# A change to a kernel

A Trainium2 kernel in raw Bass. Each change is traced through the code before it is run; then its result is given, and at the end why.

## The inputs

From the reference program:

~~~python
D_MODEL = 1024
BATCH = 1
SEQ = 1024
DEPTH = 2
CHUNK = 64
HEAD_DIM = 64
N_HEADS = D_MODEL // HEAD_DIM
A_BLOCK = 128
A_GROUP_CH = 128
A_WIDTH = D_MODEL
A_GROUPS = A_WIDTH // A_GROUP_CH
B_HEADS = N_HEADS
IDX_HEADS = 8
IDX_DIM = 64
TOPK_MAX = 256
Q_BLOCK = 128
C_HEADS = N_HEADS
C_KV_HEADS = N_HEADS // 8
WINDOW = 128
WINDOW_CHUNKS = WINDOW // CHUNK
N_BUCKETS = 32
MAX_DISTANCE = 128
D_FF = 4 * D_MODEL
EPS = 1e-6
N_EVEN = (DEPTH + 1) // 2
N_ODD = DEPTH // 2
EVEN_IN_WIDTHS = (A_WIDTH, A_WIDTH, B_HEADS * HEAD_DIM, HEAD_DIM, HEAD_DIM,
                  IDX_HEADS * IDX_DIM, IDX_DIM, IDX_HEADS)
EVEN_OUT_WIDTH = A_WIDTH + B_HEADS * HEAD_DIM
ODD_IN_WIDTH = C_HEADS * HEAD_DIM + 2 * C_KV_HEADS * HEAD_DIM
kernel_name = "hybrid_streaming_gmlp_dsa_swa_block"
_drawn_inputs = setup_inputs
def setup_inputs(seed: int = 0) -> dict:
    key = jax.random.key(seed)
    ks = jax.random.split(key, 16)
    f32 = jnp.float32
    nrm = lambda k, shape, scale: jax.random.normal(k, shape, f32) * scale
    return {
        "x": nrm(ks[0], (BATCH, SEQ, D_MODEL), 1.0),
        "rel_bias": nrm(ks[1], (N_BUCKETS, N_HEADS), 0.5),
        "norm_g": 1.0 + nrm(ks[2], (DEPTH, 4, D_MODEL), 0.05),
        "ffn_w1": nrm(ks[3], (DEPTH, D_MODEL, D_FF), D_MODEL ** -0.5),
        "ffn_w2": nrm(ks[4], (DEPTH, D_FF, D_MODEL), D_FF ** -0.5),
        "ab_w_in": nrm(ks[5], (N_EVEN, D_MODEL, sum(EVEN_IN_WIDTHS)), D_MODEL ** -0.5),
        "ab_w_out": nrm(ks[6], (N_EVEN, EVEN_OUT_WIDTH, D_MODEL), EVEN_OUT_WIDTH ** -0.5),
        "a_w_s": nrm(ks[7], (N_EVEN, A_GROUPS, A_BLOCK, A_BLOCK), A_BLOCK ** -0.5),
        "a_b_s": 1.0 + nrm(ks[8], (N_EVEN, A_GROUPS, A_BLOCK), 0.01),
        "a_ln_g": 1.0 + nrm(ks[9], (N_EVEN, A_WIDTH), 0.05),
        "a_ln_b": nrm(ks[10], (N_EVEN, A_WIDTH), 0.02),
        "c_w_in": nrm(ks[11], (N_ODD, D_MODEL, ODD_IN_WIDTH), D_MODEL ** -0.5),
        "c_w_out": nrm(ks[12], (N_ODD, C_HEADS * HEAD_DIM, D_MODEL), (C_HEADS * HEAD_DIM) ** -0.5),
        "c_sinks": nrm(ks[13], (N_ODD, C_HEADS), 1.0),
    }
def setup_inputs(seed=0):
    import zlib
    import numpy as np
    out = dict(_drawn_inputs(seed))
    spreads = {}
    factors = {}
    for name, (base, spread) in spreads.items():
        noise = np.random.default_rng([zlib.crc32(name.encode()), seed]).standard_normal(out[name].shape)
        drawn = base * np.exp(spread * noise) if base else spread * noise
        out[name] = __import__('jax').numpy.asarray(drawn.astype(out[name].dtype))
    for name, factor in factors.items():
        out[name] = (out[name] * factor).astype(out[name].dtype)
    return out
~~~

## The kernel

This version passes the check below. Parts that the changes do not touch are left out, as marked.

~~~python
import math
import numpy as np
import concourse.bass as bass
from concourse import mybir
F32 = mybir.dt.float32
F32R = mybir.dt.float32r
ALU = mybir.AluOpType
ACT = mybir.ActivationFunctionType
P = 128
T = 1024
D = 1024
FF = 4 * D
HD = 64
HEADS = 16
IDX_HEADS = 8
TOPK = 256
CHUNK = 64
NB = T // P
KT = D // P
GROUPS = 8
HG = 4
# ... lines 22 to 30 left out
FAR = 1.0e38
# ... lines 32 to 34 left out
T_U = T_Q + 8
T_O0 = T_U + 8
T_F0 = T_O0 + 16
T_P1 = T_F0 + 64
T_O1 = T_P1 + 10
T_F1 = T_O1 + 8
T_END = T_F1 + 64
LOOK = 3
# ... lines 43 to 48 left out
A_F0 = A_N1 + 16
A_N2 = A_F0 + 64
A_P1 = A_N2 + 16
A_SM1 = A_P1 + 20
A_N3 = A_SM1 + 2
A_F1 = A_N3 + 16
# ... lines 55 to 63 stand in the diff
SCORES = [(b + e, h) for b in range(2, NB, 2) for h in range(IDX_HEADS) for e in range(2)]
KEYS0 = [b + 1 for b in range(NB)]
KEYS1 = [min(2, b + 1) for b in range(NB)]
C_TOT0 = HG * sum(KEYS0)
# ... lines 68 to 73 stand in the diff
            c_in, c_out, sinks, ident_c, onehot_c, out):
    def at(name, shape, dt, off):
        return nc.alloc_sbuf_tensor_at(name, shape, dt, offset=BASE_KB + off)
    K = 1024
# ... lines 78 to 85 left out
    ident = const("ident", [P, P])
# ... lines 87 to 111 left out
    nsink = const("neg_sinks", [P, HEADS])
# ... lines 113 to 116 left out
    whl = at("w_split", [P, 4, 2, 1024], F32R, 24 * K)
    XT0 = 56 * K
    D0 = 120 * K
# ... lines 120 to 123 left out
    acc = at("acc", [P, NB, D], F32, D0 + 32 * K)
# ... lines 125 to 148 left out
    ls = at("logits", [P, 2, 4, T], F32, XT0)
# ... lines 150 to 154 left out
    pT = at("probs_T", [P, 4, 2, 512], F32R, D0 + 30 * K)
    rec = at("rec_den", [HD, 2, 512], F32, D0 + 26 * K)
    osb = at("attn_out", [HD, 2, 512], F32, D0 + 48 * K)
    ohl = at("attn_out_split", [HD, 2, 2, 512], F32R, D0 + 52 * K)
    bsraw = at("b_s_rows", [33, T], F32, D0 + 74 * K)
    qst1 = at("q_tile1", [P, 4, 4, P], F32R, XT0 + 48 * K)
    q2eo1 = at("q_split1", [P, 2, 2, 512], F32R, D0 + 20 * K)
# ... lines 162 to 173 stand in the diff
    cat_heads = catd.rearrange("k (e d) l t -> d (k e) l t", d=HD)
    def S(name):
        return nc.alloc_semaphore(name)
    passed = {nc.vector.engine: S("passed_v"), nc.gpsimd.engine: S("passed_p"), nc.tensor.engine: S("passed_t")}
    w_raw = [S(f"w_raw{i}") for i in range(4)]
    w_hi, w_lo = S("w_hi"), S("w_lo")
    a_full, a_free = S("a_full"), S("a_free")
    b_full, b_free = S("b_full"), S("b_free")
# ... lines 182 to 187 left out
    h_st = S("h_st")
# ... lines 189 to 197 left out
    q_sp = [S("q_spill0"), S("q_spill1")]
# ... lines 199 to 201 left out
    ao_f, ao_hi, ao_lo, ao_sp = S("ao_f"), S("ao_hi"), S("ao_lo"), S("ao_spill")
# ... lines 203 to 206 left out
    qs_ld = [S(f"qs_ld{i}") for i in range(4)]
    l_full, l_free = S("l_full"), S("l_free")
    mb_ok, far_ok, p_ok = S("mb_ok"), S("far_min_ok"), S("p_ok")
    bm_ok = S("bias_masked")
    ri_ok = S("ri_ok")
    c_full, c_free, c_hi, pv_done = S("c_full"), S("c_free"), S("c_hi"), S("pv_done")
    oh_ok, ol_ok = S("oh_ok"), S("ol_ok")
# ... lines 214 to 219 stand in the diff
        return A_NORM[s] + 8 + 12 * th + j
    def trans_pos(s, th, kt):
        return A_NORM[s] + 12 * th + kt
    def tile_done(n):
        for s, t0 in ((0, 0), (1, T_F0), (2, T_P1), (3, T_F1)):
# ... lines 225 to 232 left out
        if n < T_Q:
            return b_full, B_AV + 8 * ((n - T_AV) // 2 + 1)
        if n < T_U:
# ... lines 236 to 250 stand in the diff
        eng.sem_inc(passed[eng.engine], 1)
    def split_hi(act, n0, i=0, steps=(8, 32)):
        if n0 >= T_END:
            return
        act.wait_ge(w_raw[n0 % 4], 16 * (n0 // 4 + 1) + 32 * i)
        if n0 >= 4:
            sem, count = tile_done(n0 - 4)
            act.wait_ge(sem, count + i * (steps[0] if sem is a_full else steps[1]))
        nc.scalar.activation(whl[:, n0 % 4, 0, :], wraw[:, n0 % 4, :], ACT.Copy).then_inc(w_hi, 1)
    def split_lo(pool, n0, i=0):
        if n0 >= T_END:
            return
        pool.wait_ge(w_hi, n0 + 1 + 8 * i)
        nc.gpsimd.tensor_tensor(whl[:, n0 % 4, 1, :], wraw[:, n0 % 4, :],
                                whl[:, n0 % 4, 0, :].bitcast(F32), ALU.subtract).then_inc(w_lo, 1)
# ... lines 266 to 269 left out
    def load_tile(sp, n0, src, i=0):
        if n0 >= 4:
            sp.wait_ge(w_lo, n0 - 3 + 8 * i)
        dst = wraw[:, n0 % 4, :]
        if len(src.shape) == 3:
            dst = dst.rearrange("p (k m) -> p k m", k=KT)
        sp.dma_start(dst, src).then_inc(w_raw[n0 % 4], 16)
    def tile_src(n):
        if n < T_AV:
            c = [COL_K, COL_IQ, COL_IQ + 128, COL_IQ + 256, COL_IQ + 384, COL_IKW][n]
            return inv[:, :, c:c + P]
        if n < T_Q:
            return inv[:, :, COL_V + P * (n - T_AV):COL_V + P * (n - T_AV + 1)]
        if n < T_U:
            return inv[:, :, COL_Q + P * (n - T_Q):COL_Q + P * (n - T_Q + 1)]
        if n < T_O0:
            return inv[:, :, COL_U + P * (n - T_U):COL_U + P * (n - T_U + 1)]
        if n < T_F0:
            return w_out[P * (n - T_O0):P * (n - T_O0 + 1), :]
        if T_P1 <= n < T_O1:
            c = ([8, 9] + list(range(8)))[n - T_P1] * P
            return cinv[:, :, c:c + P]
        if T_O1 <= n < T_F1:
            return c_out[P * (n - T_O1):P * (n - T_O1 + 1), :]
        lay, j = (0, n - T_F0) if n < T_P1 else (1, n - T_F1)
        assert j < 4
        return w1v[lay, :, :, j * P:(j + 1) * P]
    FIRST = [0, T_F0, T_P1, T_F1]
    def mm(out_ap, stat, mov, start, stop):
        return nc.tensor.matmul(out_ap, stat, mov, start=start, stop=stop)
    def project_tile(pe, n0, na0, i=0, m0=0):
# ... lines 301 to 304 left out
    def project_half(n0, f, th, m0=0):
        s = n0 % 4
        o = ps[0:P - m0, f % 4, :]
        for kt in range(KT):
# ... lines 309 to 327 left out
    def down_chunk(pe, n0, nb0, units, i=0):
        pe.wait_ge(w_lo, n0 + 2 + 8 * i)
        for t in range(NB):
            for half in range(2):
                f = nb0 + 2 * t + half
                pe.wait_ge(b_free, f - 3 + 32 * i)
                o = ps[:, 4 + f % 4, :]
                for j in range(2):
                    sh = hid[:, units[j], 0, t * P:(t + 1) * P]
                    sl = hid[:, units[j], 1, t * P:(t + 1) * P]
                    wh = whl[:, (n0 + j) % 4, 0, half * 512:(half + 1) * 512]
                    wl = whl[:, (n0 + j) % 4, 1, half * 512:(half + 1) * 512]
                    mm(o, sh, wh, j == 0, False)
                    mm(o, sh, wl, False, False)
                    last = mm(o, sl, wh, False, j == 1)
                last.then_inc(b_full, 1)
    def down_unit(n0, f, t, half, j, start, stop):
        o = ps[:, 4 + f % 4, :]
        sh = hid[:, j, 0, t * P:(t + 1) * P]
        sl = hid[:, j, 1, t * P:(t + 1) * P]
        wh = whl[:, (n0 + j) % 4, 0, half * 512:(half + 1) * 512]
        wl = whl[:, (n0 + j) % 4, 1, half * 512:(half + 1) * 512]
# ... lines 350 to 352 left out
    def down_last(pe, n0, s, units_ready):
        nb0 = B_DONE[s] - 16
# ... lines 355 to 390 left out
    def transpose_xn(pe, s, th, k0, k1):
        pe.wait_ge(n_x, 8 * s + 4 * (th + 1))
        for kt in range(k0, k1):
# ... lines 394 to 396 left out
            for j in range(4):
                last = nc.tensor.transpose(ps[:, f % 4, j * P:(j + 1) * P],
                                           xn[:, th, kt, j * P:(j + 1) * P], ident[:])
            last.then_inc(a_full, 1)
    def looped(eng, n, body, peel):
        if n - peel > 0:
            with eng.Fori(0, n - peel, 1) as i:
# ... lines 404 to 411 stand in the diff
        for b in range(NB):
            cst.append(c)
            pos.append(q)
            c += keys[b]
            q += 2 if layer else keys[b]
        return keys + keys[0:1], cst + [c], pos, c, q
    def c_user(layer, b, st, ring):
        keys, cst, pos, ctot, ptot = attn(layer)
        seq = []
        for it in (-1, 0):
# ... lines 422 to 448 left out
    def sp_norm(sp, s):
        if s == 1:
            sp.wait_ge(vl_f, GROUPS)
        else:
            sp.wait_ge(n_h, 8 * (s - 1))
            sp.wait_ge(h_st, 128 * (s - 1))
        row = norm_g[(s - 1) // 2, 1 + 2 * ((s - 1) % 2), :]
        sp.dma_start(gb[:], bcast(row, 1024)).then_inc(gb_ld, 16)
        if s % 2 == 0:
            sp.wait_ge(f_lo, CREDIT + 32 * s)
        src = x if s == 1 else hd
        def load_h(t):
            sp.dma_start(hres[:, t % 4, :], src[t * P:(t + 1) * P, :]).then_inc(h_ld[t], 16)
        for t in range(4):
            load_h(t)
        for t in range(NB):
# ... lines 465 to 468 left out
            sp.dma_start(dst[t * P:(t + 1) * P, :], acc[:, t, :]).then_inc(h_st, 16)
    def bcast(row, n):
# ... lines 471 to 493 stand in the diff
    def sp_ffn(sp, lay, L):
        def body(i):
            for j in range(8):
                if j < 4:
                    load_tile(sp, L["tf"] + 4 + j, w2[lay][bass.ds(i * 512 + j * P, P), :], i)
                elif not isinstance(i, int):
                    load_tile(sp, L["tf"] + 4 + j, w1v[lay, :, :, bass.ds(i * 512 + 512 + (j - 4) * P, P)], i)
                elif L["tf"] == T_F0:
                    load_tile(sp, T_P1 + j - 4, tile_src(T_P1 + j - 4))
        looped(sp, 8, body, 1)
    def load_units(sp, c):
# ... lines 505 to 515 stand in the diff
        def load_gain(g):
            sl = gb[:, 256 * (g % 4):256 * (g % 4) + 256]
            sp.dma_start(sl[:, 0:P], bcast(ln_g[g * P:(g + 1) * P], P)).then_inc(lg_ld[g % 4], 16)
            sp.dma_start(sl[:, P:2 * P], bcast(ln_b[g * P:(g + 1) * P], P)).then_inc(lg_ld[g % 4], 16)
# ... lines 520 to 587 left out
    def pool_program(pool):
# ... lines 589 to 606 left out
        def gains(g):
            vg = gv[:, :, g * P:(g + 1) * P]
            sl = gb[:, 256 * (g % 4):256 * (g % 4) + 256]
# ... lines 610 to 623 left out
        for g in range(GROUPS):
# ... lines 625 to 628 left out
            if g == 0:
                for s in range(2):
                    pool.wait_ge(q_sp[s], 512)
# ... lines 632 to 637 left out
            if g + 3 < GROUPS:
                gains(g + 3)
            pool.wait_ge(b_free, B_SV + 2 * (g + 1))
# ... lines 641 to 646 stand in the diff
        pool_ffn(pool, LAYERS[0])
        pool_norm(pool, 2)
        for n in range(T_P1, T_O1):
            split_lo(pool, n + LOOK)
# ... lines 651 to 660 left out
            if n == T_P1 + 6:
                pool.wait_ge(at_ld, 32)
# ... lines 663 to 668 stand in the diff
        pool_ffn(pool, LAYERS[1])
    def pool_attn(pool, layer):
        g0 = 32 * layer
        keys = attn(layer)[0]
        if layer:
            for s in range(2):
                pool.wait_ge(q_sp[s], 1024)
            pool.wait_ge(l_free, CREDIT + l_base(1) - 1)
        else:
# ... lines 678 to 683 stand in the diff
            end = mask_off(bb) + (bb + 1) * P
            m = masks[:, end - wn:end]
            if b >= 2:
                pool.wait_ge(l_free, CREDIT + l_base(layer) + l_logits(b - 2, 3) + 1 + STEP_L * i)
                own_wait(pool)
            nc.gpsimd.tensor_tensor(mb[:, b % 2, :, 0:wn], bias[:, bass.ds(4 * (i + b // NB), 4), 2 * P - wn:2 * P],
                                    m.unsqueeze(1).to_broadcast([P, 4, wn]), ALU.add).then_inc(mb_ok, 1)
        def body(i, last_step=False):
            for b in range(NB):
                g = g0 + b
                if layer == 0:
                    more = b + 2 < NB or not last_step
                    if more:
# ... lines 697 to 718 stand in the diff
            for j in range(8):
                split_lo(pool, L["tf"] + j + LOOK, i)
        for j in range(8 - LOOK):
            split_lo(pool, L["tf"] + 56 + j + LOOK)
    def act_program(act):
# ... lines 724 to 729 left out
        def squares(src, ss, t):
            nc.scalar.activation(junk[:], src, ACT.Square, scale=0.5 * D ** -0.5, accum_out=ss[:, t:t + 1]).then_inc(n_jk, 1)
            jk[0] += 1
            act.wait_ge(n_jk, jk[0])
        def square_a(t, s):
            act.wait_ge(b_free, B_DONE[s] - 16 + 2 * t + 2)
# ... lines 736 to 745 left out
        def scale(t, s):
            act.wait_ge(n_rb, 4 * (s - 1) + t // 2 + 1)
            nc.scalar.activation(xn[:, 0, :, t * P:(t + 1) * P], acc[:, t, :].rearrange("p (k m) -> p k m", k=KT), ACT.Copy,
                                 scale=rsb[:, t:t + 1]).then_inc(n_x, 1)
        def xn_high(s, th, k0, k1):
            for kt in range(k0, k1):
                f = trans_pos(s, th, kt)
                act.wait_ge(a_full, f + 1)
                nc.scalar.activation(xt[:, th, 0, kt, :], ps[:, f % 4, :], ACT.Identity,
                                     scale=gcol[:, s, kt:kt + 1]).then_inc(a_hi, 1)
# ... lines 756 to 889 left out
        for g in range(GROUPS):
# ... lines 891 to 901 left out
            if g == 0:
# ... lines 903 to 905 left out
                nc.scalar.activation(bs2[32:33, :], bsraw[32:33, :], ACT.Copy).then_inc(bs_hi, 1)
                act.wait_ge(bsr_ok, 2)
            for h in range(2):
                f = B_SV + 2 * g + h
                act.wait_ge(b_full, f + 1)
                nc.scalar.activation(svs[:, h * 512:(h + 1) * 512], ps[:, 4 + f % 4, :], ACT.Copy).then_inc(b_free, 1)
            act.wait_ge(ao_f, g + 1)
            act.wait_ge(a_free, A_U + 2 * g + 2)
# ... lines 914 to 919 stand in the diff
        act_ffn(act, LAYERS[0])
        norm(2)
        act.wait_ge(h_st, 256)
        def evac_p1(k, th, f):
# ... lines 924 to 931 left out
            elif k == 1:
                act.wait_ge(a_free, f)
                nc.scalar.activation(vT1[:, cs], b, ACT.Copy).then_inc(a_free, 1)
            else:
                fq = 2 * (k - 2) + th
                s = fq % 2
                if fq >= 2:
                    act.wait_ge(q_sp[s], 512 + 64 * (fq // 2))
                nc.scalar.activation(q2eo1[:, s, 0, :], b, ACT.Copy, scale=-HD ** -0.5).then_inc(a_hi, 1)
# ... lines 941 to 951 left out
        for k in range(2):
            f = A_SM1 + k
            act.wait_ge(a_full, f + 1)
            for kv in range(2):
# ... lines 956 to 961 stand in the diff
        act_ffn(act, LAYERS[1])
        norm_end(4)
    def act_attn(act, layer, c0):
        g0 = 32 * layer
# ... lines 966 to 975 stand in the diff
            w = keys[b] * P
# ... lines 977 to 983 stand in the diff
                                 bias=nmx[:, s, j:j + 1], accum_out=rsum[:, s, j:j + 1]).then_inc(p_ok, 1)
        def body(i, last_step=False):
            for b in range(NB):
                g = g0 + b
                more = b + 1 < NB or not last_step
                todo = list(range(4)) if more else []
                for st in range(keys[b]):
                    c = c0 + cst[b] + st
# ... lines 992 to 1005 stand in the diff
                    load_q(b + 5, i)
                elif more and not (last_step and b + 5 >= NB):
                    load_q(b + 5 - NB, i + 1)
# ... lines 1009 to 1023 stand in the diff
        def relu_square(f, k, j, th, i=0):
            s = k % 2
            act.wait_ge(a_full, f + 1 + 8 * i)
            act.wait_ge(f_lo, CREDIT + k - 1 + 8 * i)
# ... lines 1028 to 1031 left out
        def body(i, last_step=False):
            for j in range(8):
                if not last_step or j < 8 - LOOK:
                    split_hi(act, L["tf"] + 8 + j + LOOK, i)
                if j < 4:
                    for th in range(2):
                        f = L["af"] + 8 + 2 * j + th
                        k = L["f0"] + 8 + 2 * j + th
                        relu_square(f, k, j, th, i)
                        act.wait_ge(b_full, L["bf"] + 16 * (j // 2 + 1) + 32 * i)
                        square_hid(k, j, th)
# ... lines 1043 to 1045 left out
        for kt in range(KT):
            f = trans_pos(sn, 1, kt)
            act.wait_ge(a_full, f + 1)
            nc.scalar.activation(xt[:, 1, 0, kt, :], ps[:, f % 4, :], ACT.Identity,
                                 scale=gcol[:, sn, kt:kt + 1]).then_inc(a_hi, 1)
# ... lines 1051 to 1059 left out
    def dve_program(dve):
# ... lines 1061 to 1300 left out
        dve_ffn(dve, LAYERS[1], xn_low)
        last_chunk_and_norm(4)
    def dve_attn(dve, layer, c0):
# ... lines 1304 to 1309 stand in the diff
            wn = min(2, bb + 1) * P
            s = b % 2
            n = base_l + l_logits(b, j)
            d = 2 * (n % 2)
            src = ps[:, d:d + 2, :].rearrange("p a n -> p (a n)")
            dve.wait_ge(l_full, n + 1 + STEP_L * i)
            if j == 0:
                dve.wait_ge(l_free, CREDIT + n + STEP_L * i)
                if b:
                    dve.wait_ge(c_full, CREDIT + c0 + cst[b] - keys[b - 1] + i * ctot)
                else:
                    dve.wait_ge(c_full, CREDIT + c0)
                if layer:
                    dve.wait_ge(bm_ok, i + b // NB + 1)
                else:
                    dve.wait_ge(mb_ok, g0 + b + 1 + 8 * i)
            own_wait(dve)
# ... lines 1327 to 1334 stand in the diff
                return
            so_far = FAR
            if w > wn:
                nc.vector.tensor_tensor_reduce(out=ls[:, s, j, 0:w - wn], in0=src[:, 0:w - wn],
                                               in1=masks[:, mask_off(bb):mask_off(bb) + w - wn],
                                               scale=1.0, scalar=FAR, op0=ALU.add, op1=ALU.min,
                                               accum_out=mx[:, s, j:j + 1]).then_inc(far_ok, 1)
                dve.wait_ge(far_ok, 4 * (b - 2) + j + 1 + 4 * (NB - 2) * i)
                own_wait(dve)
                so_far = mx[:, s, j:j + 1]
            nc.vector.tensor_tensor_reduce(out=ls[:, s, j, w - wn:w], in0=src[:, w - wn:w],
# ... lines 1346 to 1351 stand in the diff
        def body(i, last_step=False):
# ... lines 1353 to 1358 stand in the diff
                    q = pos[b] + st
# ... lines 1360 to 1399 stand in the diff
    def dve_ffn(dve, L, xn_low):
        sn = L["stage"]
        def square_low(f, k, j, th, i=0):
            s = k % 2
            dve.wait_ge(a_free, f + 1 + 8 * i)
            dve.wait_ge(f_lo, CREDIT + k - 1 + 8 * i)
            nc.vector.tensor_tensor(sq2[:, s, :], rl2[:, s, :], rl2[:, s, :], ALU.mult).then_inc(f_sq, 1)
# ... lines 1407 to 1411 left out
        def body(i, chunks=2):
            for j in range(4):
                for th in range(2):
                    square_low(L["af"] + 8 + 2 * j + th, L["f0"] + 8 + 2 * j + th, j, th, i)
            for c in range(chunks):
                for t in range(NB):
                    acc_tile(dve, L["bf"] + 32 + 16 * c, t, i)
# ... lines 1419 to 1426 left out
                acc_tile(dve, L["bf"] + 16 * c, t, 0, first=c == 0)
# ... lines 1428 to 1430 left out
    def pe_program(pe):
# ... lines 1432 to 1467 left out
        for cp in range(4):
# ... lines 1469 to 1471 left out
            for t in range(NB):
# ... lines 1473 to 1476 left out
                for kt in range(KT):
# ... lines 1478 to 1480 left out
                    wl = whl[:, s:s + 2, 1, kt * P:(kt + 1) * P]
# ... lines 1482 to 1523 left out
    def qk(stat, kk, w, d, first=0):
        for c in range(0, w, 512):
# ... lines 1526 to 1528 left out
            last = mm(o, stat, kk[:, 1, first + c:first + c + n], False, True)
        return last
    def pe_attn(pe, layer, c0):
        g0 = 32 * layer
# ... lines 1533 to 1538 stand in the diff
        def kv_of(i):
            return (k2b[:, i // 2], v2b[:, i // 2]) if layer else (k2, v2)
        def logits(i, b, j):
            bb = b % NB
            w = keys[b] * P
            n = base_l + l_logits(b, j)
            if j == 0:
                pe.wait_ge(qs_ld[b % 4], 16 * (b // 4 + 1) + 32 * (i + 4 * layer))
# ... lines 1547 to 1552 stand in the diff
            pe.wait_ge(ri_ok, g0 + b + 1 + 8 * i)
            own_wait(pe)
# ... lines 1555 to 1558 left out
        def values(i, b, st):
            g = g0 + b
            c = c0 + cst[b] + st
            q = pos[b] + st
            kt = b + 1 - keys[b] + st
# ... lines 1564 to 1587 stand in the diff
                    if st:
# ... lines 1589 to 1614 stand in the diff
            for c in range(2):
                pe.wait_ge(f_lo, CREDIT + L["f0"] + 8 + 4 * (c + 1) + 8 * i)
                down_chunk(pe, L["tf"] + 12 + 2 * c, L["bf"] + 32 + 16 * c, (2 * c, 2 * c + 1), i)
        def up(i):
            for j in range(4):
                project_tile(pe, L["tf"] + 8 + j, L["af"] + 8 + 2 * j, i)
        project_first(pe, L["stage"])
        for c in range(2):
            pe.wait_ge(f_lo, CREDIT + L["f0"] + 6 + 2 * c)
# ... lines 1624 to 1628 left out
        down_last(pe, L["tf"] + 60, L["stage"] + 1,
                  lambda half: pe.wait_ge(f_lo, CREDIT + L["f0"] + 56 + 4 * (half + 1)))
# ... lines 1631 to 1689 left out
~~~

## The check

Each version is built for the chip and then run in the instruction-level simulator with its race detector on. The run must end, and the outputs must be finite and agree with the reference within bounds. A version can fail by a data race, a semaphore race, a deadlock, NaN or inf, wrong values, a read of memory that it has not written, or a refusal by the build. The simulator fills memory that was never written with NaN and refuses most reads of bytes that still belong to an earlier tile.

## Change 1, to the kernel above

~~~diff
--- before.py
+++ after.py
@@ -55,9 +55,9 @@
 B_AV = 0
 B_SV = B_AV + 32
 B_O0 = B_SV + 16
-B_F0 = B_O0 + 112
+B_F0 = B_O0 + 48
 B_O1 = B_F0 + 240
-B_F1 = B_O1 + 48
+B_F1 = B_O1 + 16
 B_END = B_F1 + 240
 A_NORM = [A_N0, A_N1, A_N2, A_N3]
 B_DONE = [0, B_F0, B_O1, B_F1, B_END]
@@ -68,6 +68,21 @@
 EXP_LAG = [1, 1]
 LEAD = [1, 1]
 CREDIT = 8
+def fill_steps(layer):
+    steps, k = {}, 32 * layer
+    for i in range(HG):
+        for b in range(NB):
+            if layer:
+                n = 1 if 2 * NB < i * NB + b else 0
+            else:
+                n = 0 if b == 0 else 1 if b < 5 else 2
+                if k == 16 * (i // 2 + 1):
+                    n = 0
+            steps[i, b] = list(range(k, k + n))
+            k += n
+    return steps
+FILL = [fill_steps(0), fill_steps(1)]
+FILL_TAIL = [range(32, 32), range(47, 48)]
 def mask_off(b):
     return P * (b * (b + 1) // 2)
 def program(nc, x, rel_bias, norm_g, gain_cols, w1, w2, w_in, w_out, w_s, b_s, ln_g, ln_b,
@@ -162,12 +177,24 @@
     k2b = at("k_split1", [P, 2, 2, T], F32R, D0)
     v2b = at("v_split1", [P, 2, 2, NB, HD], F32R, XT0 + 56 * K)
     vT1 = at("v_T1", [P, T], F32, D0 + 16 * K)
+    logits1 = at("logits1", [P, 2, 4, 264], F32, XT0)
+    exps1 = at("exps1", [P, 2, 4, 264], F32, XT0 + 8448)
+    pT1 = at("probs_T1", [P, 4, 2, 512], F32R, XT0 + 17 * K)
+    osb1 = at("attn_out1", [HD, 2, 512], F32, XT0 + 33 * K)
+    ohl1 = at("attn_out_split1", [HD, 2, 2, 512], F32R, XT0 + 37 * K)
+    rec1 = at("rec_den1", [HD, 2, 512], F32, D0 + 28 * K)
+    fu0 = at("unit_tile", [P, 2, 4, 2, P], F32R, D0 + 68 * K)
+    fu1 = at("unit_tile1", [P, 2, 4, 2, P], F32R, D0 + 20 * K)
+    part = at("part_sum", [P, 2, 512], F32, D0 + 76 * K)
+    first_part = at("first_part", [P, 2, 512], F32, D0 + 80 * K)
+    half_sum = at("half_sum", [P, 4, D], F32, D0 + 68 * K)
     bias1 = at("bias1", [P, HEADS, 2 * P], F32, D0 + 64 * K)
     mask1 = at("mask1", [P, 2 * P], F32, D0 + 84 * K)
     ps = nc.alloc_psum_tensor("ps", [P, 8, 512], F32)
     hd = nc.dram_tensor("h_scratch", (T, D), F32, kind="Internal").ap()
     q2d = nc.dram_tensor("q_scratch", (HG * NB, P, 4, P), F32, kind="Internal").ap()
     catd = nc.dram_tensor("cat_scratch", (16, P, 2, T), F32, kind="Internal").ap()
+    od = nc.dram_tensor("o_scratch", (T, D), F32, kind="Internal").ap()
     k2d = nc.dram_tensor("k_scratch", (P, 2, T), F32, kind="Internal").ap()
     vd = nc.dram_tensor("v_scratch", (P, 2, NB, HD), F32, kind="Internal").ap()
     lined = nc.dram_tensor("line_scratch", (2, HEADS, P, REL_SPAN), F32, kind="Internal").ap()
@@ -214,6 +241,11 @@
     o_ok = S("o_ok")
     o_sp = [S("o_spill0"), S("o_spill1")]
     u_done = S("unit_done")
+    fu_ld = [S("fill_unit_ld0"), S("fill_unit_ld1")]
+    fo_full, fo_free = S("fill_full"), S("fill_free")
+    fo_sp = [S("fill_spill0"), S("fill_spill1")]
+    fp_ld = [S("first_part_ld0"), S("first_part_ld1")]
+    od_ld = [S(f"half_sum_ld{t}") for t in range(NB)]
     cat_ld = [S("cat_ld0"), S("cat_ld1")]
     f_sq, f_hi, f_lo = S("f_sq"), S("f_hi"), S("f_lo")
     def first_pos(s, j, th):
@@ -236,15 +268,17 @@
             return a_full, A_Q + 2 * (n - T_Q + 1)
         if n < T_O0:
             return a_full, A_U + 2 * (n - T_U + 1)
+        if n < T_O0 + 8:
+            return fo_full, 16 * ((n - T_O0) // 4 + 1)
         if n < T_F0:
-            return b_full, B_O0 + 16 * ((n - T_O0) // 2 + 1)
+            return b_full, B_O0 + 16 * ((n - T_O0 - 8) // 2 + 1)
         if n < T_P1:
             i, j = divmod(n - T_F0, 8)
             return (a_full, A_F0 + 8 * i + 2 * (j + 1)) if j < 4 else (b_full, B_F0 + 32 * i + 16 * ((j - 4) // 2 + 1))
         if n < T_O1:
             return a_full, A_P1 + 2 * (n - T_P1 + 1)
         if n < T_F1:
-            return b_full, B_O1 + 16 * ((n - T_O1) // 2 + 1)
+            return fo_full, 48
         i, j = divmod(n - T_F1, 8)
         return (a_full, A_F1 + 8 * i + 2 * (j + 1)) if j < 4 else (b_full, B_F1 + 32 * i + 16 * ((j - 4) // 2 + 1))
     def own_wait(eng):
@@ -404,8 +438,8 @@
                 body(i)
         for i in range(n - peel, n):
             body(i)
-    LAYERS = [dict(tf=T_F0, af=A_F0, bf=B_F0, to=T_O0, bo=B_O0, chunks=8, stage=1, f0=0),
-              dict(tf=T_F1, af=A_F1, bf=B_F1, to=T_O1, bo=B_O1, chunks=4, stage=3, f0=64)]
+    LAYERS = [dict(tf=T_F0, af=A_F0, bf=B_F0, to=T_O0, bo=B_O0, first=4, chunks=8, stage=1, f0=0),
+              dict(tf=T_F1, af=A_F1, bf=B_F1, to=T_O1, bo=B_O1, first=2, chunks=4, stage=3, f0=64)]
     def attn(layer):
         keys = KEYS1 if layer else KEYS0
         cst, pos, c, q = [], [], 0, 0
@@ -471,23 +505,64 @@
         return bass.AP(row.tensor, row.offset, [[0, P], [1, n]])
     def sp_attn(sp, layer):
         g0 = 32 * layer
-        def body(i, last_step=False):
+        out_split = ohl1 if layer else ohl
+        units = fu1 if layer else fu0
+        def fill_units(u):
+            grp, t = (0, u - 16) if layer else divmod(u, 8)
+            for l in range(2):
+                sp.dma_start(units[:, u % 2, :, l, :].bitcast(F32),
+                             catd[4 * grp:4 * grp + 4, :, l, t * P:(t + 1) * P].rearrange("k p t -> p k t")).then_inc(fu_ld[u % 2], 16)
+        def od_tile(k):
+            t, half = divmod(k % 16, 2)
+            return od[t * P:(t + 1) * P, half * 512:(half + 1) * 512]
+        def after_fill(k):
+            sp.wait_ge(fo_free, k + 1)
+            u = k // 2
+            if k % 2 and u + 2 < (24 if layer else 16):
+                fill_units(u + 2)
+            if layer:
+                return
+            sp.dma_start(od_tile(k), part[:, k % 2, :]).then_inc(fo_sp[k % 2], 16)
+            if 16 <= k + 2 < 32:
+                sp.wait_ge(fo_sp[k % 2], 16 * ((k + 2 - 16) // 2 + 1))
+                sp.dma_start(first_part[:, k % 2, :], od_tile(k + 2)).then_inc(fp_ld[k % 2], 16)
+        def spill(i, b):
+            sp.wait_ge(ol_ok, CREDIT + g0 + 8 * i + b + 1)
+            first = (2 * i if layer else 2 * i + 8) * 2
+            for l in range(2):
+                sp.dma_start(cat_heads[:, first:first + 4, l, b * P:(b + 1) * P],
+                             out_split[:, b % 2, l, :].bitcast(F32).rearrange("p (j t) -> p j t", j=4)).then_inc(o_sp[b % 2], 16)
+        if layer == 0:
+            sp.wait_ge(ao_sp, 16 * GROUPS)
+            fill_units(0)
+            fill_units(1)
+        for i in range(HG):
             for b in range(NB):
-                if last_step and b == NB - 2:
+                if layer and (i, b) == (2, 0):
+                    for e in range(2):
+                        sp.wait_ge(q_sp[e], 1024)
+                        sp.wait_ge(o_sp[e], 16 + 512 + 256)
+                    fill_units(16)
+                    fill_units(17)
+                if (i, b) == (HG - 1, NB - 2):
                     sp.wait_ge(l_free, CREDIT + l_base(layer) + l_logits(NB - 1, 3) + 1 + STEP_L * i)
-                    for e in range(2 if layer else 0):
-                        sp.wait_ge(o_sp[e], 16 + 512 + 128)
-                    load_units(sp, 0)
-                spill(i, b, i, g0 + b)
-        def spill(i, b, hg, g):
-            sp.wait_ge(ol_ok, CREDIT + g + 1 + 8 * i)
-            first = (2 * hg if layer else 2 * hg + 8) * 2
-            for l in range(2):
-                sp.dma_start(cat_heads[:, bass.ds(first, 4), l, b * P:(b + 1) * P],
-                             ohl[:, b % 2, l, :].bitcast(F32).rearrange("p (j t) -> p j t", j=4)).then_inc(o_sp[b % 2], 16)
-        with sp.Fori(0, HG - 1, 1) as i:
-            body(i)
-        body(HG - 1, True)
+                    for e in range(2):
+                        sp.wait_ge(o_sp[e], 16 + 512 + 384 if layer else 16 + 128)
+                    load_units(sp, 2 if layer else 4)
+                spill(i, b)
+                for k in FILL[layer][i, b]:
+                    after_fill(k)
+                if (i, b) == (0, 1):
+                    for n in range(4, 8):
+                        load_tile(sp, (T_O1 if layer else T_O0) + n, tile_src((T_O1 if layer else T_O0) + n))
+                if not layer and (i, b) == (2, 1):
+                    for n in range(T_O0 + 8, T_O0 + 12):
+                        load_tile(sp, n, tile_src(n))
+                if not layer and (i, b) == (HG - 1, NB - 2):
+                    for e in range(2):
+                        sp.wait_ge(fo_sp[e], 16 * 16)
+                    for t in range(4):
+                        sp.dma_start(half_sum[:, t, :], od[t * P:(t + 1) * P, :]).then_inc(od_ld[t], 16)
     def toeplitz(l, h, n):
         return bass.AP(lined.tensor, (l * HEADS + h) * P * REL_SPAN + P - 1,
                        [[REL_SPAN - 1, P], [P * REL_SPAN, n], [1, 2 * P]])
@@ -505,11 +580,17 @@
         sp.dma_start(hid[:, 2 * (c % 2):2 * (c % 2) + 2].bitcast(F32).rearrange("p k l t -> p k (l t)"),
                      catd[2 * c:2 * c + 2].rearrange("k p l t -> p k (l t)")).then_inc(cat_ld[c % 2], 16)
     def sp_out(sp, L):
-        for c in range(L["chunks"]):
-            if c >= 2:
-                sp.wait_ge(b_full, L["bo"] + 16 * (c - 1))
-            if c:
+        first = L["first"]
+        if first == 2:
+            sp.wait_ge(fo_free, 48)
+        for c in range(first, L["chunks"]):
+            if c >= first + 2:
+                sp.wait_ge(b_full, L["bo"] + 16 * (c - first - 1))
+            if c > first:
                 load_units(sp, c)
+            if c == first and first == 4:
+                for t in range(4, NB):
+                    sp.dma_start(acc[:, t, :], od[t * P:(t + 1) * P, :]).then_inc(od_ld[t], 16)
             for n in (L["to"] + 2 * c + 4, L["to"] + 2 * c + 5):
                 load_tile(sp, n, tile_src(n))
     def sp_program(sp):
@@ -641,6 +722,7 @@
             nc.gpsimd.tensor_tensor(gu[:], svs[:], gu[:], ALU.mult).then_inc(ao_f, 1)
             pool.wait_ge(ao_hi, g + 1)
             nc.gpsimd.tensor_tensor(aohl[:, 1], gu[:], aohl[:, 0].bitcast(F32), ALU.subtract).then_inc(ao_lo, 1)
+        split_lo(pool, T_O0 + 3)
         pool_attn(pool, 0)
         pool_out(pool, LAYERS[0])
         pool_norm(pool, 1)
@@ -663,6 +745,7 @@
                 for hg in range(HG):
                     rows = bias1[:, 4 * hg:4 * hg + 4, :]
                     nc.gpsimd.tensor_tensor(rows, rows, mask1[:].unsqueeze(1).to_broadcast([P, 4, 2 * P]), ALU.add).then_inc(bm_ok, 1)
+        split_lo(pool, T_O1 + 3)
         pool_attn(pool, 1)
         pool_out(pool, LAYERS[1])
         pool_norm(pool, 3)
@@ -678,6 +761,7 @@
             pool.wait_ge(at_ld0, 16)
             pool.wait_ge(ao_sp, 16 * GROUPS)
             pool.wait_ge(mask_ok, 2)
+        out, out_split = (osb1, ohl1) if layer else (osb, ohl)
         def mask_bias(i, b):
             bb = b % NB
             wn = min(2, bb + 1) * P
@@ -697,22 +781,25 @@
                         mask_bias(i, b + 2)
                     pool.wait_ge(mb_ok, g0 + (b + 3 if more else NB) + 8 * i)
                 pool.wait_ge(oh_ok, g + 1 + 8 * i)
-                nc.gpsimd.tensor_tensor(ohl[:, b % 2, 1, :], osb[:, b % 2, :], ohl[:, b % 2, 0, :].bitcast(F32),
+                nc.gpsimd.tensor_tensor(out_split[:, b % 2, 1, :], out[:, b % 2, :], out_split[:, b % 2, 0, :].bitcast(F32),
                                         ALU.subtract).then_inc(ol_ok, 1)
                 pool.wait_ge(ol_ok, CREDIT + g + 1 + 8 * i)
+                if not layer and i % 2 and b >= NB - 2:
+                    n = T_O0 + 4 * (i // 2 + 1) + 2 * (b - NB + 2)
+                    split_lo(pool, n)
+                    split_lo(pool, n + 1)
         if layer == 0:
             mask_bias(0, 0)
             mask_bias(0, 1)
             pool.wait_ge(mask_ok, 8)
             pool.wait_ge(at_ld, 16)
-        with pool.Fori(0, HG - 1, 1) as i:
-            body(i)
-        body(HG - 1, True)
+        for i in range(HG):
+            body(i, i == HG - 1)
     def pool_norm(pool, s):
         for j in range(LOOK):
             split_lo(pool, FIRST[s] + j)
     def pool_out(pool, L):
-        for n in range(L["to"] + LOOK, L["tf"]):
+        for n in range(L["tf"] - 4, L["tf"]):
             split_lo(pool, n)
     def pool_ffn(pool, L):
         with pool.Fori(0, 7, 1) as i:
@@ -914,6 +1001,7 @@
             if g:
                 act.wait_ge(ao_sp, 16 * g)
             nc.scalar.activation(aohl[:, 0], gu[:], ACT.Copy).then_inc(ao_hi, 1)
+        split_hi(act, T_O0 + 3)
         act_attn(act, 0, 0)
         act_out(act, LAYERS[0])
         norm(1)
@@ -956,6 +1044,7 @@
                 last = nc.scalar.activation(v2b[:, kv, 0, 4 * k:4 * k + 4, :],
                                             ps[:, f % 4, :].rearrange("p (b e d) -> p b e d", b=4, e=2)[:, :, kv, :], ACT.Copy)
             last.then_inc(a_hi, 1)
+        split_hi(act, T_O1 + 3)
         act_attn(act, 1, C_TOT0)
         act_out(act, LAYERS[1])
         norm(3)
@@ -966,10 +1055,12 @@
         base_l = l_base(layer)
         keys, cst, pos, ctot, ptot = attn(layer)
         qt = qst1 if layer else qst
+        probs, den = (pT1, rec1) if layer else (pT, rec)
+        out, out_split = (osb1, ohl1) if layer else (osb, ohl)
         for s_ in range(2):
             act.wait_ge(q_sp[s_], 512 * (layer + 1))
         def load_q(b, hg):
-            act.dma_start(qt[:, b % 4].bitcast(F32), q2d[bass.ds(hg * NB + b, 1)].rearrange("a p j t -> p (a j) t")).then_inc(qs_ld[b % 4], 16)
+            act.dma_start(qt[:, b % 4].bitcast(F32), q2d[hg * NB + b]).then_inc(qs_ld[b % 4], 16)
         for b in range(4):
             load_q(b, 0)
         def exps(i, b, j):
@@ -977,7 +1068,7 @@
             s = b % 2
             act.wait_ge(l_free, CREDIT + base_l + l_logits(b, j) + 1 + STEP_L * i)
             if layer:
-                nc.scalar.activation(ls[:, s, j, 6 * P - w:6 * P + 1], ls[:, s, j, 2 * P - w:2 * P + 1], ACT.Exp, scale=-1.0,
+                nc.scalar.activation(exps1[:, s, j, 2 * P - w:2 * P + 1], logits1[:, s, j, 2 * P - w:2 * P + 1], ACT.Exp, scale=-1.0,
                                      bias=nmx[:, s, j:j + 1], accum_out=rsum[:, s, j:j + 1]).then_inc(p_ok, 1)
                 return
             nc.scalar.activation(ls[:, s, j, 0:w], ls[:, s, j, 0:w], ACT.Exp, scale=-1.0,
@@ -992,14 +1083,14 @@
                     q = pos[b] + st
                     act.wait_ge(c_full, CREDIT + c + 1 + i * ctot)
                     act.wait_ge(pv_done, CREDIT + c0 + c_user(layer, b, st, 4) + 1 + i * ctot)
-                    nc.scalar.activation(pT[:, q % 4, 0, :], ps[:, 4 + q % 2, :], ACT.Copy).then_inc(c_hi, 1)
+                    nc.scalar.activation(probs[:, q % 4, 0, :], ps[:, 4 + q % 2, :], ACT.Copy).then_inc(c_hi, 1)
                     if todo and st >= EXP_LAG[layer]:
                         exps(i, b + 1, todo.pop(0))
                 n = base_l + l_dens(b, last_step)
                 act.wait_ge(l_full, n + 1 + STEP_L * i)
                 act.wait_ge(l_free, CREDIT + n + STEP_L * i)
                 act.wait_ge(o_ok, CREDIT + g - 1 + 8 * i)
-                nc.scalar.activation(rec[:, b % 2, :], ps[0:HD, 2 * (n % 2), :], ACT.Copy).then_inc(l_free, 1)
+                nc.scalar.activation(den[:, b % 2, :], ps[0:HD, 2 * (n % 2), :], ACT.Copy).then_inc(l_free, 1)
                 for j in todo:
                     exps(i, b + 1, j)
                 if b + 5 < NB:
@@ -1009,15 +1100,18 @@
                 act.wait_ge(o_ok, CREDIT + g + 1 + 8 * i)
                 sp_c = 16 + (b // 2) * 32 + 128 * (i + 4 * layer)
                 act.wait_ge(o_sp[b % 2], sp_c)
-                nc.scalar.activation(ohl[:, b % 2, 0, :], osb[:, b % 2, :], ACT.Copy).then_inc(oh_ok, 1)
+                nc.scalar.activation(out_split[:, b % 2, 0, :], out[:, b % 2, :], ACT.Copy).then_inc(oh_ok, 1)
+                if not layer and i % 2 and b >= NB - 2:
+                    n = T_O0 + 4 * (i // 2 + 1) + 2 * (b - NB + 2)
+                    split_hi(act, n)
+                    split_hi(act, n + 1)
         for j in range(4):
             exps(0, 0, j)
         load_q(4, 0)
-        with act.Fori(0, HG - 1, 1) as i:
-            body(i)
-        body(HG - 1, True)
+        for i in range(HG):
+            body(i, i == HG - 1)
     def act_out(act, L):
-        for n in range(L["to"] + LOOK, L["tf"]):
+        for n in range(L["tf"] - 4, L["tf"]):
             split_hi(act, n)
     def act_ffn(act, L):
         sn = L["stage"]
@@ -1304,6 +1398,7 @@
         g0 = 32 * layer
         base_l = l_base(layer)
         keys, cst, pos, ctot, ptot = attn(layer)
+        probs, den, out = (pT1, rec1, osb1) if layer else (pT, rec, osb)
         def logits(i, b, j):
             bb = b % NB
             w = keys[b] * P
@@ -1327,8 +1422,8 @@
             if layer:
                 head = 4 * (i + b // NB) + j
                 if j == 0 and bb < 2:
-                    nc.vector.tensor_copy(ls[:, s, :, 2 * P], nsink[:, head:head + 4])
-                nc.vector.tensor_tensor_reduce(out=ls[:, s, j, 2 * P - w:2 * P], in0=src[:, 0:w],
+                    nc.vector.tensor_copy(logits1[:, s, :, 2 * P], nsink[:, head:head + 4])
+                nc.vector.tensor_tensor_reduce(out=logits1[:, s, j, 2 * P - w:2 * P], in0=src[:, 0:w],
                                                in1=bias1[:, head, 2 * P - w:2 * P],
                                                scale=1.0, scalar=nsink[:, head:head + 1], op0=ALU.add, op1=ALU.min,
                                                accum_out=nmx[:, s, j:j + 1]).then_inc(l_free, 1)
@@ -1346,6 +1441,19 @@
                                            in1=mb[:, s, j, 0:wn],
                                            scale=1.0, scalar=so_far, op0=ALU.add, op1=ALU.min,
                                            accum_out=nmx[:, s, j:j + 1]).then_inc(l_free, 1)
+        def take_fill(k):
+            dve.wait_ge(fo_full, k + 1)
+            t, half = divmod(k % 16, 2)
+            if layer:
+                nc.vector.tensor_copy(acc[:, t, half * 512:(half + 1) * 512], ps[:, 7, :]).then_inc(fo_free, 1)
+                return
+            if k >= 2:
+                dve.wait_ge(fo_sp[k % 2], 16 * (k // 2))
+            if k < 16:
+                nc.vector.tensor_copy(part[:, k % 2, :], ps[:, 7, :]).then_inc(fo_free, 1)
+                return
+            dve.wait_ge(fp_ld[k % 2], 16 * ((k - 16) // 2 + 1))
+            nc.vector.tensor_tensor(part[:, k % 2, :], ps[:, 7, :], first_part[:, k % 2, :], ALU.add).then_inc(fo_free, 1)
         def denominators(i, b):
             dve.wait_ge(p_ok, 4 * (g0 + b) + 4 + 32 * i)
             nc.vector.reciprocal(rinv[:, b % 2, :], rsum[:, b % 2, :]).then_inc(ri_ok, 1)
@@ -1353,6 +1461,7 @@
             for b in range(NB):
                 g = g0 + b
                 s = b % 2
+                fills = FILL[layer][i, b]
                 todo = list(range(4)) if b + 1 < NB or not last_step else []
                 for st in range(keys[b]):
                     c = c0 + cst[b] + st
@@ -1360,40 +1469,51 @@
                     if todo:
                         logits(i, b + 1, todo.pop(0))
                     dve.wait_ge(c_hi, c + 1 + i * ctot)
-                    nc.vector.tensor_tensor(pT[:, q % 4, 1, :], ps[:, 4 + q % 2, :], pT[:, q % 4, 0, :].bitcast(F32),
+                    nc.vector.tensor_tensor(probs[:, q % 4, 1, :], ps[:, 4 + q % 2, :], probs[:, q % 4, 0, :].bitcast(F32),
                                             ALU.subtract).then_inc(c_free, 1)
                     if st == 0:
                         denominators(i, b)
+                    if st == 2 and len(fills) == 2:
+                        take_fill(fills[0])
                 for j in todo:
                     logits(i, b + 1, j)
+                if fills:
+                    take_fill(fills[-1])
                 dve.wait_ge(pv_done, CREDIT + c0 + cst[b] + keys[b] + i * ctot)
                 dve.wait_ge(l_free, CREDIT + base_l + l_dens(b, last_step) + 1 + STEP_L * i)
                 dve.wait_ge(ol_ok, CREDIT + g - 1 + 8 * i)
-                nc.vector.tensor_tensor(osb[:, s, :], ps[0:HD, 6 + s, :], rec[:, s, :], ALU.mult).then_inc(o_ok, 1)
+                nc.vector.tensor_tensor(out[:, s, :], ps[0:HD, 6, :], den[:, s, :], ALU.mult).then_inc(o_ok, 1)
         for j in range(4):
             logits(0, 0, j)
         dve.wait_ge(l_free, CREDIT + base_l + l_logits(0, 3) + 1)
         dve.sem_inc(l_free, 1)
-        if layer == 0:
-            with dve.Fori(0, HG - 1, 1) as i:
-                body(i)
-        else:
-            for i in range(HG - 1):
-                body(i)
-        body(HG - 1, True)
+        if layer:
+            dve.wait_ge(h_st, 256)
+        for i in range(HG):
+            body(i, i == HG - 1)
+        for k in FILL_TAIL[layer]:
+            take_fill(k)
     def dve_out(dve, L):
-        dve.wait_ge(o_sp[0], 16 + (512 if L["chunks"] == 8 else 1024))
-        dve.wait_ge(o_sp[1], 16 + (512 if L["chunks"] == 8 else 1024))
-        for c in range(L["chunks"] - 2):
+        if L["first"] == 2:
+            dve.wait_ge(fo_free, 48)
+            return
+        dve.wait_ge(o_sp[0], 16 + 512)
+        dve.wait_ge(o_sp[1], 16 + 512)
+        for c in range(2):
             for t in range(NB):
-                acc_tile(dve, L["bo"] + 16 * c, t, 0, first=c == 0)
-    def acc_tile(dve, nb0, t, i, first=False):
+                if c == 0:
+                    dve.wait_ge(od_ld[t], 16)
+                acc_tile(dve, L["bo"] + 16 * c, t, 0, other=half_sum if c == 0 and t < 4 else None)
+    def acc_tile(dve, nb0, t, i, first=False, other=None):
         for half in range(2):
             f = nb0 + 2 * t + half
             a = acc[:, t, half * 512:(half + 1) * 512]
             dve.wait_ge(b_full, f + 1 + 32 * i)
             if first:
                 nc.vector.tensor_copy(a, ps[:, 4 + f % 4, :]).then_inc(b_free, 1)
+                continue
+            if other is not None:
+                nc.vector.tensor_tensor(a, ps[:, 4 + f % 4, :], other[:, t, half * 512:(half + 1) * 512], ALU.add).then_inc(b_free, 1)
                 continue
             dve.wait_ge(b_free, f - 15 + 32 * i)
             nc.vector.tensor_tensor(a, a, ps[:, 4 + f % 4, :], ALU.add).then_inc(b_free, 1)
@@ -1533,6 +1653,8 @@
         base_l = l_base(layer)
         keys, cst, pos, ctot, ptot = attn(layer)
         qt = qst1 if layer else qst
+        probs = pT1 if layer else pT
+        units = fu1 if layer else fu0
         if layer == 0:
             pe.wait_ge(o_sp[0], 16)
             pe.wait_ge(o_sp[1], 16)
@@ -1547,6 +1669,35 @@
             pe.wait_ge(l_free, CREDIT + n - 1 + STEP_L * i)
             kk = kv_of(i + b // NB if layer else 0)[0]
             qk(qt[:, b % 4, j, :], kk, w, n % 2, (bb + 1) * P - w).then_inc(l_full, 1)
+        def fill(k, j0, j1):
+            n0 = T_O1 if layer else T_O0 + 4 * (k // 16)
+            u = k // 2
+            half = k % 2
+            if j0 == 0:
+                pe.wait_ge(w_lo, n0 + 4)
+                pe.wait_ge(fu_ld[u % 2], 32 * (u // 2 + 1))
+                pe.wait_ge(fo_free, k)
+                own_wait(pe)
+            for j in range(j0, j1):
+                sh = units[:, u % 2, j, 0, :]
+                sl = units[:, u % 2, j, 1, :]
+                wh = whl[:, (n0 + j) % 4, 0, half * 512:(half + 1) * 512]
+                wl = whl[:, (n0 + j) % 4, 1, half * 512:(half + 1) * 512]
+                mm(ps[:, 7, :], sh, wh, j == 0, False)
+                mm(ps[:, 7, :], sh, wl, False, False)
+                last = mm(ps[:, 7, :], sl, wh, False, j == 3)
+            if j1 == 4:
+                last.then_inc(fo_full, 1)
+        def fill_plan(i, b):
+            fills = FILL[layer][i, b]
+            if len(fills) == 2:
+                return {0: (fills[0], 0, 2), 1: (fills[0], 2, 4), 4: (fills[1], 0, 2), 5: (fills[1], 2, 4)}
+            if not fills:
+                return {}
+            k = fills[0]
+            if keys[b] == 1:
+                return {0: (k, 0, 2), "end": (k, 2, 4)}
+            return {0: (k, 0, 2), min(2, keys[b] - 1): (k, 2, 3), "end": (k, 3, 4)}
         def denominators(i, b, last_step):
             n = base_l + l_dens(b, last_step)
             pe.wait_ge(l_free, CREDIT + n - 1 + STEP_L * i)
@@ -1564,24 +1715,33 @@
             vv = kv_of(i)[1]
             pe.wait_ge(c_free, CREDIT + c + 1 + i * ctot)
             if st == 0:
-                pe.wait_ge(o_ok, CREDIT + g - 1 + 8 * i)
-            o = ps[0:HD, 6 + b % 2, :]
-            mm(o, vv[:, 0, kt, :], pT[:, q % 4, 0, :], st == 0, False)
-            mm(o, vv[:, 0, kt, :], pT[:, q % 4, 1, :], False, False)
-            mm(o, vv[:, 1, kt, :], pT[:, q % 4, 0, :], False, st == keys[b] - 1).then_inc(pv_done, 1)
+                pe.wait_ge(o_ok, CREDIT + g + 8 * i)
+            o = ps[0:HD, 6, :]
+            mm(o, vv[:, 0, kt, :], probs[:, q % 4, 0, :], st == 0, False)
+            mm(o, vv[:, 0, kt, :], probs[:, q % 4, 1, :], False, False)
+            mm(o, vv[:, 1, kt, :], probs[:, q % 4, 0, :], False, st == keys[b] - 1).then_inc(pv_done, 1)
         def body(i, last_step=False):
             for b in range(NB):
                 g = g0 + b
                 todo = list(range(4)) if b + 1 < NB or not last_step else []
+                fills = fill_plan(i, b)
                 for _ in range(LEAD[layer] if todo else 0):
                     logits(i, b + 1, todo.pop(0))
+                if 0 in fills:
+                    fill(*fills[0])
                 pe.wait_ge(p_ok, 4 * g + 4 + 32 * i)
                 for st in range(keys[b]):
                     q = pos[b] + st
+                    if st and st in fills:
+                        fill(*fills[st])
                     pe.wait_ge(c_free, CREDIT + c0 + c_user(layer, b, st, 2) + 1 + i * ctot)
                     for j in range(4):
-                        first = (6 - keys[b] if layer else 0) + st
-                        last = nc.tensor.transpose(ps[:, 4 + q % 2, j * P:(j + 1) * P], ls[:, b % 2, j, first * P:(first + 1) * P], ident[:])
+                        if layer:
+                            first = 2 - keys[b] + st
+                            e = exps1[:, b % 2, j, first * P:(first + 1) * P]
+                        else:
+                            e = ls[:, b % 2, j, st * P:(st + 1) * P]
+                        last = nc.tensor.transpose(ps[:, 4 + q % 2, j * P:(j + 1) * P], e, ident[:])
                     last.then_inc(c_full, 1)
                     if todo:
                         logits(i, b + 1, todo.pop(0))
@@ -1589,26 +1749,27 @@
                         values(i, b, st - 1)
                 for j in todo:
                     logits(i, b + 1, j)
+                if "end" in fills:
+                    fill(*fills["end"])
                 denominators(i, b, last_step)
                 values(i, b, keys[b] - 1)
         for j in range(4):
             logits(0, 0, j)
         pe.wait_ge(l_full, base_l + l_logits(0, 3) + 1)
         pe.sem_inc(l_full, 1)
-        if layer == 0:
-            with pe.Fori(0, HG - 1, 1) as i:
-                body(i)
-        else:
-            for i in range(HG - 1):
-                body(i)
-        body(HG - 1, True)
+        for i in range(HG):
+            body(i, i == HG - 1)
+        for k in FILL_TAIL[layer]:
+            fill(k, 0, 4)
     def pe_out(pe, L):
+        first = L["first"]
         def units(c):
-            pe.wait_ge(cat_ld[c % 2], 16 * (c // 2 + 1) + (64 if L["chunks"] == 4 else 0))
-        pe.wait_ge(o_ok, CREDIT + (32 if L["chunks"] == 8 else 64))
-        for c in range(L["chunks"] - 2):
+            pe.wait_ge(cat_ld[c % 2], 16 * ((c - first) // 2 + 1) + (32 if first == 2 else 0))
+        pe.wait_ge(o_ok, CREDIT + (32 if first == 4 else 64))
+        pe.wait_ge(fo_free, 32 if first == 4 else 48)
+        for c in range(first, L["chunks"] - 2):
             units(c)
-            down_chunk(pe, L["to"] + 2 * c, L["bo"] + 16 * c, (2 * (c % 2), 2 * (c % 2) + 1))
+            down_chunk(pe, L["to"] + 2 * c, L["bo"] + 16 * (c - first), (2 * (c % 2), 2 * (c % 2) + 1))
         down_last(pe, L["tf"] - 4, L["stage"], lambda half: units(L["chunks"] - 2 + half))
     def pe_ffn(pe, L):
         def chunks(i):
~~~

### Trace

1. Hunks in order.
- Constants: `B_F0 = B_O0 + 48` and `B_F1 = B_O1 + 16`. `fill_steps`, `FILL` and `FILL_TAIL` are added.
- Buffers: logits1, exps1, pT1, osb1, ohl1, rec1, fu0, fu1, part, first_part, half_sum, and DRAM `od`.
- Semaphores: fu_ld, fo_full, fo_free, fo_sp, fp_ld, od_ld.
- `tile_done`: the first eight T_O0 tiles and the T_O1 tiles that reach its `n < T_F1` branch now answer to fo_full.
- `sp_attn` is unrolled and gains fill loads, part spills, early weight loads and half_sum loads. `sp_out` starts at `first` and loads acc[4..7] from od.
- Pool and ACT: weight splits inside attention; layer-1 operands renamed.
- DVE: `take_fill`, one output bank (6), new `dve_out` and `acc_tile`.
- PE: `fill` in bank 7, values in bank 6, `pe_out` from `first`.

2. Fill counts, layer 0. For i=0, b=1..4 give one each and b=5..7 two each, so k=0..9. For i=1, b=1..4 give 10..13, b=5 gives 14,15, then `k == 16` stops it. i=2 gives 16..25. i=3 gives 26..29, then 30,31 at b=5. The tail is empty. Layer 1: `2 * NB < i * NB + b` starts at (2,1), giving 7+8=15 fills, k=32..46, and the tail holds 47. All 16 half-tiles of each pass are covered.

3. Do the B counts agree? In layer 0, chunks 4 and 5 take 32 and `down_last` 16, which is 48. In layer 1 `range(2, 2)` is empty, leaving 16. `B_DONE[s] - 16` therefore lands on `down_last`'s first slot in both layers.

4. Banks. Values for b now open bank 6 after `pe.wait_ge(o_ok, CREDIT + g + 8 * i)`, which is the previous block's normalisation read. Bank 7 is written by `fill` after `fo_free, k`, DVE's read of the previous fill. The last bank-7 users before the first fill are the svs products. ACT reads them, Pool waits `b_free, B_SV + 2 * (g + 1)`, and Pool later issues `split_lo(pool, T_O0 + 3)`, which the first fill awaits through `w_lo, n0 + 4`. `pe_out` waits fo_free 32 before the b ring returns to bank 7. A fill split over several steps stays one accumulation group alone in its bank, so no other `first_mm` clears its bits.

5. Could the weight ring deadlock? T_O0+4..7 are loaded at (0,1) needing w_lo up to T_O0+4, which Pool supplies before attention. ACT splits them at (1,6) and (1,7) after fo_full 16; fill 15 runs at (1,5). T_O0+8..11 load at (2,1) needing w_lo T_O0+8, met at (1,7). They are split at (3,6),(3,7) after fo_full 32, met at (3,5). Fill 16 runs at (2,1) and awaits w_lo T_O0+8. No cycle appears.

6. The od round trip. After k=14, SP waits fo_sp[0] for 16 (spill 0) and reads od tile 16 (the same DRAM as tile 0) into first_part[0]. DVE at k=16 waits fp_ld[0] 16. A middle trip: after k=20, fo_sp[0] must reach 16*((22-16)//2+1)=64, which covers spills 0,2,4,6; tile 22 is spill 6's. part[k%2] is rewritten only after `fo_sp, 16 * (k // 2)`. Every byte is written before it is read.

7. half_sum spans D0+68K to 84K, over fu0 (68-76K), part (76-80K) and first_part (80-84K). It is loaded at (3,6) after `fo_sp[e], 16 * 16`, all 32 spills, and after fo_free 32. All readers of the three buffers are finished.

8. Unit loads. `load_units(4)` reads units 8,9, written by i=0; o_sp 16+128 is awaited. `load_units(5)` has no wait of its own. Does anything order it after the i=1 spills? ACT at (3,7) waits o_sp[1] 16+96+384 and at (3,6) o_sp[0] 16+96+384, and SP then waits ol_ok for those blocks. All of i=0..2 has therefore landed. Chunks 6 and 7 wait b_full +16 and +32, which need DVE past its o_sp 528 waits.

9. The acc loads in `sp_out`: `sp.dma_start(acc[:, t, :], od[...])` for t=4..7. acc begins at D0+32K with 4 KiB per t, so t=4 is 48-52K, t=5 is 52-56K, t=6 is 56-60K, t=7 is 60-64K. Layer 0's osb sits at 48-52K and ohl at 52-60K: slot 0 at 52-56K, slot 1 at 56-60K, on partitions 0..63. Who still uses those bytes?
- osb: Pool's last read ends before ol_ok for (3,7), which SP awaits in `spill`; ACT's read came before. Closed.
- ohl slot 1: `spill(3,7)` issues two SP DMAs that read it and add to o_sp[1]. The next printed SP work is `sp_out`, whose first trip (c=4) skips `c >= first + 2` and `c > first`, then issues the acc loads. Nothing printed waits on SP, before these loads, for o_sp[1] to reach 16+512.
- ohl slot 0: the spill of (3,6) reads it. SP's later fo_sp waits and its wait on ol_ok (3,7) do not cover it. ACT at (3,7) looks at o_sp[1], not o_sp[0].

10. Does sharing the SP queue order the pair? The Trainium skill's DMA page says the only order a kernel author has is the completion semaphore, and that nothing orders DMAs across the 16 engines. ohl covers 64 partitions and acc 128, so the split over engines differs as well. The writes of acc[5] and acc[6] can thus meet the spill's reads of ohl. The o_sp 16+512 waits stand in `dve_out`, on DVE, and hold only DVE's arithmetic, not this DMA. Lines 520 to 587, which hold the calls, are left out, so a wait between `sp_attn` and `sp_out` cannot be excluded.

11. `tile_done` for T_O1+4..7 now gives fo_full 48. These tiles are read by `down_last`, not by a fill. ACT's `split_hi` of T_F1..T_F1+3 writes the same whl slots and tests fo_full 48, true before `down_last` runs. Previously the count was B_O1+48, the last product. Whether ACT reaches those splits only after `square_a`'s b_free waits lies in unprinted lines. This is a second possible race of the same kind.

12. Layer-1 space: logits1 and exps1 end at 16896 bytes, below pT1 at 17408. pT1 ends at 33K, osb1 at 37K, ohl1 at 45K, and qst1 starts at 48K. fu1 reuses q2eo1 after q_sp 1024. DVE's copies into acc follow h_st 256. exps1's extra column is the sink copied into logits1. These hold.

13. Weighing: counts, weight ring, banks and the DRAM round trip close. The acc[5] and acc[6] loads over ohl have no printed wait on the last spills; step 11 is a weaker suspicion of the same class. The forecast is an unordered SBUF write by DMA against the final layer-0 spill's reads, reported as a data race. The remaining doubt is a wait in the unprinted SP lines.

Verdict before the run: it fails with a data race (chance of passing: 30 in 100).

### Result

The version passed the check. It also gave the right result on a Trainium2 chip.

## Why change 1 passed

A near version failed with a semaphore race:

~~~text
SemaphoreRace: DVE (I-5961) waits for semaphore $196 fill_spill >= 16, which can be met by SP (I-360) (incremented it to 16) and also by SP (I-375) (incremented it to 32): on hardware the wait may pass after either.
~~~

From that version to this one (the hunks that bear on the fault; 3 others are left out):

~~~diff
--- before.py
+++ after.py
@@ -244,7 +244,7 @@
     fu_ld = [S("fill_unit_ld0"), S("fill_unit_ld1")]
     fo_full, fo_free = S("fill_full"), S("fill_free")
-    fo_sp = S("fill_spill")
+    fo_sp = [S("fill_spill0"), S("fill_spill1")]
     fp_ld = [S("first_part_ld0"), S("first_part_ld1")]
-    od_ld = S("half_sum_ld")
+    od_ld = [S(f"half_sum_ld{t}") for t in range(NB)]
     cat_ld = [S("cat_ld0"), S("cat_ld1")]
     f_sq, f_hi, f_lo = S("f_sq"), S("f_hi"), S("f_lo")
@@ -523,7 +523,7 @@
             if layer:
                 return
-            sp.dma_start(od_tile(k), part[:, k % 2, :]).then_inc(fo_sp, 16)
+            sp.dma_start(od_tile(k), part[:, k % 2, :]).then_inc(fo_sp[k % 2], 16)
             if 16 <= k + 2 < 32:
-                sp.wait_ge(fo_sp, 16 * (k + 2 - 16 + 1))
+                sp.wait_ge(fo_sp[k % 2], 16 * ((k + 2 - 16) // 2 + 1))
                 sp.dma_start(first_part[:, k % 2, :], od_tile(k + 2)).then_inc(fp_ld[k % 2], 16)
         def spill(i, b):
@@ -560,7 +560,8 @@
                         load_tile(sp, n, tile_src(n))
                 if not layer and (i, b) == (HG - 1, NB - 2):
-                    sp.wait_ge(fo_sp, 16 * 32)
+                    for e in range(2):
+                        sp.wait_ge(fo_sp[e], 16 * 16)
                     for t in range(4):
-                        sp.dma_start(half_sum[:, t, :], od[t * P:(t + 1) * P, :]).then_inc(od_ld, 16)
+                        sp.dma_start(half_sum[:, t, :], od[t * P:(t + 1) * P, :]).then_inc(od_ld[t], 16)
     def toeplitz(l, h, n):
         return bass.AP(lined.tensor, (l * HEADS + h) * P * REL_SPAN + P - 1,
@@ -1448,5 +1449,5 @@
                 return
             if k >= 2:
-                dve.wait_ge(fo_sp, 16 * (k - 1))
+                dve.wait_ge(fo_sp[k % 2], 16 * (k // 2))
             if k < 16:
                 nc.vector.tensor_copy(part[:, k % 2, :], ps[:, 7, :]).then_inc(fo_free, 1)
~~~

The easiest place to break is the count on the part-sum spills. SP sends spill k, a DMA out of `part[:, k % 2, :]`, after `sp.wait_ge(fo_free, k + 1)`. DVE overwrites that half only after `dve.wait_ge(fo_sp[k % 2], 16 * (k // 2))`.

In the near version all spills raised one `fo_sp`, and DVE waited for `16 * (k - 1)`, which is 16 at k=2. Spill 1 needs only fill 1, so spills 0 and 1 can be in flight together. The message shows this: I-5961 waits for 16, while I-360 takes the semaphore to 16 and I-375 to 32. Those are likely spills 0 and 1.

The rule is the message's, and the Trainium skill's DMA page agrees: a DMA's 16 increments arrive separately, so two DMAs in flight together on one semaphore can fill each other's count.

With `fo_sp[k % 2]`, spill k+2 waits for `fo_free` k+3. DVE gives that only after its wait for spill k. So each semaphore has at most one spill in flight: k=2 waits for 16, k=31 waits for 240 after the fifteen odd spills 1 to 29, and SP's final wait is 256 on each. SP's `16 * ((k + 2 - 16) // 2 + 1)` names spills that DVE has already waited for.

The trace in hindsight. Step 9 decided the forecast. Its overlap is real: `acc[:, 5]` and `acc[:, 6]` lie over `ohl`. But the trace turned its "Nothing printed waits" into the leading fault, although step 10 noted that the lines which hold the two calls are left out. The version passed with the race detector on, but what orders that pair is not shown in the printed lines.

Step 6 quoted the decisive DVE wait and named the spills that one count covers. It never asked whether a later spill's increments could also meet a count. The `fo_free` chain through `take_fill` and `after_fill` answers that.

Step 11 is unsound. `for s, t0 in ((0, 0), (1, T_F0), (2, T_P1), (3, T_F1))` stands ahead in `tile_done`, and its body is left out. The old formula gives `B_O1 + 64` for `T_O1 + 6` and `T_O1 + 7`, not the stated 48, while the old stage had only 48 products. So that branch likely never served those tiles. Whether its suspected race exists in this version is not shown by the printed lines.

To carry over. When DMAs through a two-slot buffer signal completion, list every DMA that can be in flight on each semaphore, and check for each wait that the next one on it which the wait does not count cannot start before either that wait has passed or the increments which that wait counts have landed.
